# A change to a kernel

A Trainium2 kernel in Tile. Each change is traced through the code before it is run; then its result is given, and at the end why.

## The inputs

From the reference program:

~~~python
D_MODEL = 1024
BATCH = 1
SEQ = 1024
DEPTH = 1
N_MIXERS = 2
N_META = 16
FOX_HEADS = 16
FOX_HEAD_DIM = D_MODEL // FOX_HEADS
FOX_Q_BLOCK = 128
HGRN_EXPAND = 128
HGRN_HEADS = D_MODEL // HGRN_EXPAND
HGRN_DK = HGRN_EXPAND
HGRN_DV = D_MODEL // HGRN_HEADS
HGRN_CHUNK = 64
FFN_HIDDEN = -(-8 * D_MODEL // (3 * 256)) * 256
N_FOX = (DEPTH + N_MIXERS - 1) // N_MIXERS
N_HGRN = DEPTH // N_MIXERS
EPS = 1e-6
kernel_name = "fox_hgrn2_interleaved_meta_trunk"
_drawn_inputs = setup_inputs
def setup_inputs(seed: int = 0) -> dict:
    key = jax.random.key(seed)
    ks = jax.random.split(key, 18)
    D = D_MODEL
    nrm = lambda k, shape, fan: jax.random.normal(k, shape, jnp.float32) * fan ** -0.5
    gain = lambda k, shape: 1.0 + 0.02 * jax.random.normal(k, shape, jnp.float32)
    return {
        "x": jax.random.normal(ks[0], (BATCH, SEQ, D), jnp.float32),
        "meta_tokens": jax.random.normal(ks[1], (N_META, D), jnp.float32),
        "attn_norm": gain(ks[2], (DEPTH, D)),
        "ffn_norm": gain(ks[3], (DEPTH, D)),
        "final_norm": gain(ks[4], (D,)),
        "fox_w_in": nrm(ks[5], (N_FOX, D, 4 * D + FOX_HEADS), D),
        "fox_b_f": jax.random.uniform(ks[6], (N_FOX, FOX_HEADS), jnp.float32, 1.0, 4.0),
        "fox_q_norm": gain(ks[7], (N_FOX, FOX_HEAD_DIM)),
        "fox_k_norm": gain(ks[8], (N_FOX, FOX_HEAD_DIM)),
        "fox_w_out": nrm(ks[9], (N_FOX, D, D), D),
        "hgrn_w_in": nrm(ks[10], (N_HGRN, D, 4 * D), D),
        "hgrn_lower_bounds": 0.1 * jax.random.normal(ks[11], (DEPTH, D), jnp.float32),
        "hgrn_g_norm": gain(ks[12], (N_HGRN, HGRN_DV)),
        "hgrn_w_out": nrm(ks[13], (N_HGRN, D, D), D),
        "ffn_w_in": nrm(ks[14], (DEPTH, D, 2 * FFN_HIDDEN), D),
        "ffn_w_out": nrm(ks[15], (DEPTH, FFN_HIDDEN, D), FFN_HIDDEN),
    }
def setup_inputs(seed=0):
    import zlib
    import numpy as np
    out = dict(_drawn_inputs(seed))
    spreads = {}
    factors = {'meta_tokens': 3.561,
     'attn_norm': 8.0,
     'ffn_norm': 4.117,
     'final_norm': 2.873,
     'fox_q_norm': 8.0,
     'fox_k_norm': 8.0}
    for name, (base, spread) in spreads.items():
        noise = np.random.default_rng([zlib.crc32(name.encode()), seed]).standard_normal(out[name].shape)
        drawn = base * np.exp(spread * noise) if base else spread * noise
        out[name] = __import__('jax').numpy.asarray(drawn.astype(out[name].dtype))
    for name, factor in factors.items():
        out[name] = (out[name] * factor).astype(out[name].dtype)
    return out
~~~

## The kernel

This version passes the check below. Parts that the changes do not touch are left out, as marked.

~~~python
from contextlib import ExitStack
import concourse.bass as bass
import concourse.tile as tile
from concourse import bass_isa, mybir
from concourse._compat import with_exitstack
from concourse.masks import make_identity
F32 = mybir.dt.float32
F32R = mybir.dt.float32r
AF = mybir.ActivationFunctionType
ALU = mybir.AluOpType
AX = mybir.AxisListType
RED_MAX = bass_isa.ReduceOp.max
P = 128
D = 1024
L = 1040
META = 16
NK = 8
NT = 9
HID = 2816
NHT = HID // P
NHP = NHT // 2
EPS = 1e-6
NEG = -1.0e30
FILL = (0, 3, 6, 9)
ACT_SET = "natural_log_exp_and_others"
SILU_SET = "silu_and_others"
def f32v(ap):
    return ap.bitcast(F32)
@with_exitstack
def fox_block(ctx, tc, hT, hN, wqkvg, w0f, w0g, wo, w1, w2, g_attn, g_ffn, g_fin, g_q, g_k, b_f, out):
    nc = tc.nc
    PS = bass.MemoryType.PSUM
    cpool = ctx.enter_context(tc.tile_pool(name="cpool", bufs=1))
    dpool = ctx.enter_context(tc.tile_pool(name="dpool", bufs=1, space=bass.MemoryType.DRAM))
    nc.scalar.preload_act_table_set(ACT_SET)
    ident = cpool.tile([P, P], F32, tag="ident", name="ident")
    make_identity(nc, ident)
    epsb = cpool.tile([P, 1], F32, tag="epsb", name="epsb")
    nc.gpsimd.memset(epsb, EPS)
    gd = dpool.tile([NK, P, D], F32, tag="gd", name="gd")
    ogd = dpool.tile([NK - 1, P, D], F32, tag="ogd", name="ogd")
    rxd = dpool.tile([NT, P], F32, tag="rxd", name="rxd")
    hd = dpool.tile([NK, P, D], F32, tag="hd", name="hd")
    hnd = dpool.tile([4, P, D], F32, tag="hnd", name="hnd")
    gq_d = {
        n: dpool.tile([NHP, P, 512], F32, tag=f"q{n}", name=f"q{n}")
        for n in ("a11", "a12", "a22", "s1", "s2", "s3", "s4")
    }
    def rsqrt_newton(pool, y, v, shape, tag, tmp=None):
        y0, a = tmp or [pool.tile(shape, F32, tag=tag + u, name=tag + u) for u in ("y0", "a")]
        nc.scalar.activation(y0, v, AF.Ln, bias=epsb[: shape[0]], scale=1.0)
        nc.scalar.activation(y0, y0, AF.Exp, bias=0.0, scale=-0.5)
        nc.vector.tensor_tensor(a, y0, y0, ALU.mult)
        nc.vector.scalar_tensor_tensor(a, v, EPS, a, ALU.add, ALU.mult)
        nc.vector.tensor_scalar(a, a, -0.5, 1.5, ALU.mult, ALU.add)
        nc.vector.tensor_tensor(y, a, y0, ALU.mult)
    big = ctx.enter_context(tc.tile_pool(name="big", bufs=1))
    wp = ctx.enter_context(tc.tile_pool(name="wp", bufs=2))
    ap_ = ctx.enter_context(tc.tile_pool(name="ap", bufs=2))
    sm = ctx.enter_context(tc.tile_pool(name="sm", bufs=1))
    ps = ctx.enter_context(tc.tile_pool(name="ps", bufs=2, space=PS))
    BANKS = {'m': 4, 'S': 3, 'O': 1}
    def bank(tag, name):
        return ps.tile([P, 512], F32, tag=tag, name=name, bufs=BANKS[tag])
    gA = big.tile([P, NK], F32, tag="gA", name="gA")
    nc.sync.dma_start(gA, g_attn)
    def stage_w_k(p, k, w):
        n = 400 if p == 0 else 512
        raw = wp.tile([P, 512], F32, tag="wraw", name=f"wraw{p}_{k}", bufs=3)
        if p == 0:
            nc.sync.dma_start(raw[:, :n], w0f[k])
        else:
            nc.sync.dma_start(raw[:, :512], wqkvg[p - 1, k])
        wh = wp.tile([P, 512], F32R, tag="wh", name=f"wh{p}_{k}", bufs=8)
        wl = wp.tile([P, 512], F32R, tag="wl", name=f"wl{p}_{k}", bufs=8)
        nc.scalar.copy(wh[:, :n], raw[:, :n])
        eng = nc.gpsimd if p == 0 else nc.vector
        eng.tensor_tensor(wl[:, :n], raw[:, :n], f32v(wh[:, :n]), ALU.subtract)
        w[0].append(wh)
        w[1].append(wl)
    def stage_w(p):
        w = ([], [])
        for k in range(NK):
            stage_w_k(p, k, w)
        return w
    BUFS = {"sb": 10, "rm": 4, "raw": 4, "tmp": 4, "cmb": 6}
    NARROW = 3
    def t512(tag, name, dt=F32):
        return ap_.tile([P, 512], dt, tag=tag, name=name, bufs=BUFS[tag])
    xhb = big.tile([P, NK, D], F32R, tag="xh", name="xhb")
    xlb = big.tile([P, NK, D], F32R, tag="xl", name="xlb")
    xh = [xhb[:, k] for k in range(NK)]
    xl = [xlb[:, k] for k in range(NK)]
    xtail = big.tile([P, 48 * NK + 80], F32R, tag="xtail", name="xtail")
    nc.gpsimd.memset(f32v(xtail), 0.0)
    xlast = [xtail[:, 48 * k : 48 * k + P] for k in range(NK)]
    one = big.tile([P, 1], F32, tag="one", name="one")
    nc.gpsimd.memset(one, 1.0)
    pss = bank("O", "pss")
    xsum = ap_.tile([P, L], F32, tag="K", name="xsum", bufs=2)
    w0 = ([], [])
    for k in range(NK):
        if k == 0:
            stage_w_k(0, k, w0)
        xr = ap_.tile([P, L], F32, tag="VKV"[k % 3], name=f"xr{k}", bufs=2)
# ... lines 106 to 111 left out
        for cs in (slice(0, 512), slice(512, D)) if k == 0 else (slice(0, D),):
            nc.scalar.mul(xh[k][:, cs], xr[:, cs], g)
            nc.vector.scalar_tensor_tensor(xl[k][:, cs], xr[:, cs], g, f32v(xh[k][:, cs]), ALU.mult, ALU.subtract)
        th, tl = xlast[k][:, 0:16], xlast[k][:, 32:48]
        nc.vector.tensor_scalar(th, xr[:, D:L], g, None, ALU.mult)
        nc.vector.scalar_tensor_tensor(tl, xr[:, D:L], g, f32v(th), ALU.mult, ALU.subtract)
        if k == 0:
            nc.scalar.activation(xsum, xr, AF.Square, bias=0.0, scale=1.0)
        else:
            nc.scalar.activation(xr, xr, AF.Square, bias=0.0, scale=1.0)
            nc.vector.tensor_tensor(xsum, xsum, xr, ALU.add)
    gq = big.tile([P, 1], F32, tag="gq", name="gq")
    gk = big.tile([P, 1], F32, tag="gk", name="gk")
    nc.sync.dma_start(gq, g_q)
    nc.sync.dma_start(gk, g_k)
    gqk = big.tile([P, 1], F32, tag="gqk", name="gqk")
    nc.vector.tensor_scalar(gqk, gq, gk, 0.125, ALU.mult, ALU.mult)
    bfb = big.tile([P, 16], F32, tag="bfb", name="bfb")
    nc.sync.dma_start(bfb, b_f.partition_broadcast(P))
    for j in range(NT):
        cs = slice(D, L) if j == 0 else slice((j - 1) * P, j * P)
        nc.tensor.matmul(pss[: cs.stop - cs.start, j : j + 1], lhsT=xsum[:, cs], rhs=one, start=True, stop=True)
    vx = big.tile([P, NT], F32, tag="vx", name="vx")
    nc.gpsimd.memset(vx, 1.0)
    nc.vector.tensor_scalar(vx[:, 1:], pss[:, 1:NT], 1.0 / D, None, ALU.mult)
    nc.vector.tensor_scalar(vx[:META, 0:1], pss[:META, 0:1], 1.0 / D, None, ALU.mult)
    rx = big.tile([P, NT], F32, tag="rx", name="rx")
    rsqrt_newton(sm, rx, vx, [P, NT], "rx")
    rx2 = big.tile([P, NT], F32, tag="rx2", name="rx2")
    nc.vector.tensor_tensor(rx2, rx, rx, ALU.mult)
    nc.vector.tensor_scalar(rx2, rx2, 1.0 / 64.0, None, ALU.mult)
    fraw = t512("tmp", "fraw")[:, :144].rearrange("p (a b) -> p a b", a=NT)
    nbias = [big.tile([P, NT, 16], F32, tag=f"nb{c}", name=f"nb{c}") for c in range(2)]
    state = {}
    def proj_begin(p):
        st = state[p] = {}
        st["raw"] = [t512("raw", f"raw{p}_{t}").rearrange("p (j c) -> p j c", j=2) for t in range(4)]
        st["raw0"] = ap_.tile([P, P], F32, tag="raw0", name=f"raw0_{p}", bufs=1)
        st["V"] = ap_.tile([P, NT, P], F32, tag="V", name=f"V{p}", bufs=2)
        st["ssq"] = sm.tile([P, NT, 4], F32, tag="ssq", name=f"ssq{p}", bufs=2)
        nc.gpsimd.memset(st["ssq"], 1.0)
    def proj_mm(p, j, k, pj):
        cols = slice(P if j == 0 else 0, 400 if p == 0 else 384)
        wh, wl = (w[k][:, cols] for w in st_w[p])
        o = pj[:, cols]
        if j == 0:
            nc.tensor.matmul(o, lhsT=xlast[k], rhs=wh, start=(k == 0), stop=False)
            nc.tensor.matmul(o, lhsT=xlast[k], rhs=wl, start=False, stop=(k == NK - 1))
        else:
            sl = slice((j - 1) * P, j * P)
            nc.tensor.matmul(o, lhsT=xh[k][:, sl], rhs=wh, start=(k == 0), stop=False)
            nc.tensor.matmul(o, lhsT=xh[k][:, sl], rhs=wl, start=False, stop=False)
            nc.tensor.matmul(o, lhsT=xl[k][:, sl], rhs=wh, start=False, stop=(k == NK - 1))
    def proj_evac(p, j, pj):
        st = state[p]
        q0, heads, m = (P, slice(2, 4), META) if j == 0 else (0, slice(0, 4), P)
        src = pj
        if j == 0:
            n = 400 if p == 0 else 384
            src = t512("tmp", f"last{p}")[:META]
            nc.scalar.copy(src[:, P:n], pj[32:48, P:n])
            nc.vector.tensor_tensor(src[:, P:n], pj[:META, P:n], src[:, P:n], ALU.add)
        if p == 0:
            nc.vector.tensor_copy(fraw[:m, j, :], src[:m, 384:400])
        sq = t512("tmp", f"sq{p}_{j}")
        nc.scalar.activation(sq[:m, q0:256], src[:m, q0:256], AF.Square, bias=0.0, scale=1.0)
        raw = st["raw0"][:m] if j == 0 else st["raw"][(j - 1) // 2][:, (j - 1) % 2]
        nc.scalar.copy(raw, src[:m, q0:256])
        nc.vector.tensor_reduce(
            st["ssq"][:m, j, heads], sq[:m, q0:256].rearrange("p (h d) -> p h d", d=64), AX.X, ALU.add
        )
        if j == 0:
            nc.vector.tensor_scalar(st["V"][:m, 0], src[:m, 256:384], rx[:m, j : j + 1], None, ALU.mult)
        else:
            v = ap_.tile([P, P], F32, tag="vr", name=f"vr{p}_{j}", bufs=3)
            nc.vector.tensor_scalar(v, src[:, 256:384], rx[:, j : j + 1], None, ALU.mult)
            nc.sync.dma_start(st["V"][META:, j - 1], v[: P - META])
            nc.sync.dma_start(st["V"][:META, j], v[P - META :])
    def proj_unit(p, j):
        if j == 0:
            proj_begin(p)
        pj = bank("m", f"pj{p}_{j}")
        for k in range(NK):
            proj_mm(p, j, k, pj)
        proj_evac(p, j, pj)
    def forget_unit():
        z = t512("sb", "fz")[:, :144].rearrange("p (a b) -> p a b", a=NT)
        zm = t512("sb", "fzm")[:META, :16]
        nc.gpsimd.memset(z[:, 0], 30000.0)
        for o, j, n, k in ((zm.unsqueeze(1), slice(0, 1), META, 1), (z[:, 1:], slice(1, NT), P, 8)):
            nc.vector.tensor_tensor(o, fraw[:n, j], rx[:n, j].unsqueeze(2).broadcast_to([n, k, 16]), ALU.mult)
            nc.vector.tensor_tensor(o, o, bfb[:n].unsqueeze(1).broadcast_to([n, k, 16]), ALU.add)
        nc.sync.dma_start(z[P - META :, 0], zm)
        a = t512("sb", "fa")[:, :144].rearrange("p (a b) -> p a b", a=NT)
        nc.scalar.activation(a, z, AF.Abs, bias=0.0, scale=1.0)
        nc.scalar.activation(a, a, AF.Exp, bias=0.0, scale=-1.0)
        nc.scalar.activation(a, a, AF.Ln, bias=1.0, scale=1.0)
        lf = t512("sb", "flf")[:, :160].rearrange("p (a b) -> p a b", b=16)
        nc.gpsimd.memset(lf[:, NT], 0.0)
        nc.vector.scalar_tensor_tensor(lf[:, :NT], z, 0.0, a, ALU.min, ALU.subtract)
        pre = t512("sb", "fpre")[:, :144].rearrange("p (a b) -> p a b", a=NT)
        nc.vector.memset(pre[:, 0], 0.0)
        for j in range(1, NT):
            nc.vector.tensor_tensor(pre[:, j], pre[:, j - 1], lf[:, j - 1], ALU.add)
        ones = t512("sb", "ones")[:, :P]
# ... lines 217 to 233 left out
    def norm_unit(p, b):
        st = state[p]
        js = slice(5 * b, 5 + 4 * b)
        w = 5 - b
        tn = t512("tmp", f"nt{p}_{b}")
        v, r, *tn = (tn[:, 4 * w * q : 4 * w * q + 4 * w].rearrange("p (a b) -> p a b", b=4) for q in range(4))
        nc.vector.tensor_tensor(v, st["ssq"][:, js], rx2[:, js].unsqueeze(2).broadcast_to([P, w, 4]), ALU.mult)
        rsqrt_newton(None, r, v, [P, w, 4], "n", tn)
        nc.vector.tensor_tensor(r, r, rx[:, js].unsqueeze(2).broadcast_to([P, w, 4]), ALU.mult)
        for t in (2 * b, 2 * b + 1):
            o = st["raw"][t].rearrange("p j (h d) -> p (j h) d", h=4)
            rs = slice(1 - b + 2 * (t - 2 * b), 3 - b + 2 * (t - 2 * b))
            rr = r[:, rs].rearrange("p j h -> p (j h)").unsqueeze(2).broadcast_to([P, 8, 64])
            nc.vector.tensor_tensor(o, o, rr, ALU.mult)
        if b == 0:
            o = st["raw0"][:META].rearrange("p (h d) -> p h d", h=2)
            nc.vector.tensor_tensor(o, o, r[:META, 0, 2:4].unsqueeze(2).broadcast_to([META, 2, 64]), ALU.mult)
    def stack_unit(p, b):
        st = state[p]
        if b == 0:
            st["Q"] = [[None, None], [None, None]]
            st["K"] = [ap_.tile([P, L], F32R, tag="K", name=f"K{p}_{e}", bufs=2) for e in range(2)]
        def split(src, w, hi, lo, gain):
            if gain is not None:
                nc.scalar.mul(hi, src[:, :w], gain)
                nc.vector.scalar_tensor_tensor(lo, src[:, :w], gain, f32v(hi), ALU.mult, ALU.subtract)
            else:
                nc.scalar.copy(hi, src[:, :w])
                nc.vector.tensor_tensor(lo, src[:, :w], f32v(hi), ALU.subtract)
        def put_k(parts, pos):
            for e in range(2):
                for u in range(2):
                    nc.sync.dma_start(
                        f32v(st["K"][e][64 * u : 64 * u + 64, pos]), f32v(parts[u][64 * e : 64 * e + 64])
                    )
        def window(which):
            pt = bank("m", f"pt{'qk'[which]}{p}_{b}")
            for i in range(4):
                t = st["raw"][2 * b + i // 2][:, i % 2, which * P : (which + 1) * P]
                nc.tensor.transpose(pt[:, i * P : (i + 1) * P], t, ident)
            return pt
        pt = window(1)
        t = [t512("tmp", f"tk{p}_{b}_{u}", F32R) for u in range(2)]
        split(pt, 512, t[0], t[1], None)
        put_k(t, slice(META + 512 * b, META + 512 * b + 512))
        pt = window(0)
        t = [t512("tmp", f"tq{p}_{b}_{u}", F32R) for u in range(2)]
        split(pt, 512, t[0], t[1], gqk)
        for e in range(2):
            q = st["Q"][e][b] = ap_.tile(
                [P, D], F32R, tag="Q", name=f"Q{p}_{e}_{b}", bufs=4
            ).rearrange("p (u t) -> p u t", u=2)
            for v in range(2):
                for u in range(2):
                    nc.sync.dma_start(f32v(q[64 * v : 64 * v + 64, u]), f32v(t[u][64 * e : 64 * e + 64]))
        if b == 0:
            pt = bank("m", f"ptl{p}")
            nc.tensor.transpose(pt[:, :META], st["raw0"][:META], ident[:META, :META])
            t = [ap_.tile([P, META], F32R, tag=f"tl{u}", name=f"tl{p}_{u}") for u in range(2)]
            split(pt, META, t[0], t[1], None)
            put_k(t, slice(0, META))
    ones = cpool.tile([P, 64], F32, tag="ones", name="ones")
    nc.gpsimd.memset(ones, 1.0)
    def attn_scores(p, e, c):
        st = state[p]
        b = META + 512 * c
        js = [j for j in range(NT) if j * P < b + 512]
        head = 2 * p + e
        q, kk = st["Q"][e][c], st["K"][e]
        sts = []
        rm = t512("rm", f"rm{head}_{c}")
        for j in js:
            s = max(0, j * P - b)
            w = 512 - s
            n = P if w > META else META
            s0 = min(s, 256) if w > META else s
            psx = bank("S", f"S{head}_{c}_{j}")
            nc.tensor.matmul(psx[:n, s0:], lhsT=kk[:, j * P : j * P + n], rhs=q[:, 0, s0:], start=True, stop=False)
            nc.tensor.matmul(psx[:n, s0:], lhsT=kk[:, j * P : j * P + n], rhs=q[:, 1, s0:], start=False, stop=True)
            if w == 512:
                sj = t512("sb", f"sb{head}_{c}_{j}")
            else:
                sj = ap_.tile([P, w], F32, tag=f"S{w}", name=f"sb{head}_{c}_{j}", bufs=NARROW)
            sj = sj[:n]
            nc.scalar.activation(
                sj, psx[:n, s:], AF.Identity, bias=nbias[c][:n, j, head : head + 1], scale=1.0
            )
            t_end = min(512, j * P + P - b)
            if t_end > s:
                nc.gpsimd.affine_select(
                    out=sj[:, : t_end - s], in_=sj[:, : t_end - s], compare_op=ALU.is_ge, fill=NEG,
                    base=b + s - j * P, pattern=[[1, t_end - s]], channel_multiplier=-1,
                )
            sts.append((j, s, n, sj))
        s1, sj1 = sts[1][1], sts[1][3]
        nc.vector.tensor_tensor(rm[:, s1:], sts[0][3][:, s1:], sj1, ALU.max)
        if s1 > 0:
            nc.vector.tensor_copy(rm[:, :s1], sts[0][3][:, :s1])
        for j, s, n, sj in sts[2:]:
            nc.vector.tensor_tensor(rm[:n, s:], rm[:n, s:], sj, ALU.max)
        nc.gpsimd.partition_all_reduce(rm, rm, P, RED_MAX)
        st[e, c] = sts, rm
    def attn_exp(p, e, c):
        sts, mx = state[p][e, c]
        for j, s, n, sj in sts:
            nc.vector.tensor_tensor(sj, sj, mx[:n, s:], ALU.subtract)
            nc.scalar.activation(sj, sj, AF.Exp, bias=0.0, scale=1.0)
    def attn_out(p, c):
        st = state[p]
        po = bank("O", f"O{p}_{c}")
        nt = len(st[0, c][0])
        for i in range(nt):
            for e in range(2):
                j, s, n, sj = st[e, c][0][i]
                r = slice(64 * e, 64 * e + 64)
                nc.tensor.matmul(po[r, s:], lhsT=st["V"][:n, j, r], rhs=sj, start=(i == 0), stop=(i == nt - 1))
        o_t = t512("cmb", f"o{p}_{c}")
        nc.scalar.copy(o_t, po)
        for i in range(1, nt):
            for e in range(2):
                total = st[e, c][0][0][3]
                j, s, n, sj = st[e, c][0][i]
                nc.gpsimd.tensor_tensor(total[:n, s:], total[:n, s:], sj, ALU.add)
        pz = bank("O", f"Z{p}_{c}")
        for e in range(2):
            nc.tensor.matmul(
                pz[64 * e : 64 * e + 64], lhsT=ones, rhs=st[e, c][0][0][3], start=True, stop=True
            )
        s_t = t512("cmb", f"s{p}_{c}")
        nc.scalar.activation(s_t, pz, AF.Ln, bias=0.0, scale=1.0)
        st["o", c] = o_t, s_t
    def gate_unit(p):
        whs, wls = gate0 if p == 0 else st_w[p]
        gs = slice(0, P) if p == 0 else slice(384, 512)
        pgs = [bank("m", f"pg{p}_{hf}") for hf in range(2)]
        for k in range(NK):
            for hf in range(2):
                sl = slice(512 * hf, 512 * hf + 512)
                pg = pgs[hf]
                nc.tensor.matmul(pg, lhsT=whs[k][:, gs], rhs=xh[k][:, sl], start=(k == 0), stop=False)
                nc.tensor.matmul(pg, lhsT=whs[k][:, gs], rhs=xl[k][:, sl], start=False, stop=False)
                nc.tensor.matmul(pg, lhsT=wls[k][:, gs], rhs=xh[k][:, sl], start=False, stop=(k == NK - 1))
        for hf in range(2):
            cs = slice(512 * hf, 512 * hf + 512)
            g = t512("tmp", f"G{p}_{hf}")
            nc.sync.dma_start(g, rxd.rearrange("(o a) b -> o (a b)", o=1)[:, P : P + D][:, cs].partition_broadcast(P))
            nc.vector.tensor_tensor(g, pgs[hf], g, ALU.mult)
            nc.sync.dma_start(gd[p, :, cs], g)
    def combine_load(p, c):
        g = state[p]["g", c] = t512("cmb", f"cg{p}_{c}")
        nc.sync.dma_start(g, gd[p, :, 512 * c : 512 * c + 512])
        a = t512("tmp", f"Ga{p}_{c}")
        nc.scalar.activation(a, g, AF.Abs, bias=0.0, scale=1.0)
        nc.scalar.activation(a, a, AF.Exp, bias=0.0, scale=-1.0)
        nc.scalar.activation(a, a, AF.Ln, bias=1.0, scale=1.0)
        nc.vector.scalar_tensor_tensor(g, g, 0.0, a, ALU.min, ALU.subtract)
    def combine_unit(p, c):
        o_t, s_t = state[p]["o", c]
        g = state[p]["g", c]
        nc.vector.tensor_tensor(g, g, s_t, ALU.subtract)
        nc.scalar.activation(g, g, AF.Exp, bias=0.0, scale=1.0)
        nc.vector.tensor_tensor(o_t, o_t, g, ALU.mult)
        if p + 1 < NK:
            nc.sync.dma_start(ogd[p, :, 512 * c : 512 * c + 512], o_t)
    h1 = []
    def oproj(hf):
        cs = slice(512 * hf, 512 * hf + 512)
        ob = big.tile([P, NK, D], F32R, tag=("xh", "xl")[hf], name=f"ob{hf}")
        def raw_tile(name, src):
            raw = wp.tile([P, 512], F32, tag="wraw", name=name, bufs=3)
            nc.sync.dma_start(raw, src)
            return raw
        def stage_o(k):
            raw = state[k]["o", hf][0] if k == NK - 1 else raw_tile(f"ogr{hf}_{k}", ogd[k, :, cs])
            nc.scalar.copy(ob[:, k, :512], raw)
            nc.vector.tensor_tensor(ob[:, k, 512:1024], raw, f32v(ob[:, k, :512]), ALU.subtract)
        def stage_wo(dc, k):
            raw = raw_tile(f"wor{hf}_{dc}_{k}", wo[k][:, 512 * dc : 512 * dc + 512])
            hi = wp.tile([P, 512], F32R, tag="wh", name=f"woh{hf}_{dc}_{k}", bufs=8)
            lo = wp.tile([P, 512], F32R, tag="wl", name=f"wol{hf}_{dc}_{k}", bufs=8)
            nc.scalar.copy(hi, raw)
            eng = nc.gpsimd if hf == 0 else nc.vector
            eng.tensor_tensor(lo, raw, f32v(hi), ALU.subtract)
            return hi, lo
        def mm(acc, i, k, w, whole=False):
            first = k == 0 or (k == NK - 1 and not whole)
            last = k == NK - 1 or (k == NK - 2 and not whole)
            oh, ol = ob[:, k, i * P : (i + 1) * P], ob[:, k, 512 + i * P : 512 + (i + 1) * P]
            nc.tensor.matmul(acc, lhsT=oh, rhs=w[0], start=first, stop=False)
            nc.tensor.matmul(acc, lhsT=oh, rhs=w[1], start=False, stop=False)
            nc.tensor.matmul(acc, lhsT=ol, rhs=w[0], start=False, stop=last)
        def add(dc, i, acc, src):
            ds_ = slice(512 * dc, 512 * dc + 512)
            nc.vector.tensor_tensor(h1[4 * hf + i][:, ds_], acc, src[:, ds_], ALU.add)
        def acc_tile(n, dc, i):
            return bank("m", f"acc{n}{hf}_{dc}_{i}")
        for dc in range(2 - hf):
            accs = [acc_tile("a", dc, i) for i in range(4)]
            for k in range(NK - 1):
                if dc == 0:
                    stage_o(k)
                w = stage_wo(dc, k)
                for i in range(4):
                    mm(accs[i], i, k, w, hf == 1)
                if k + 2 < NK:
                    yield
            if dc == 0:
                for i in range(4 * hf, 4 * hf + 4):
                    h1.append(ap_.tile([P, D], F32, tag="QQQQVVKK"[i], name=f"h1_{i}", bufs=4 if i < 4 else 2))
                    nc.sync.dma_start(h1[i], hN[META + i * P : META + (i + 1) * P, :])
            if hf == 0:
                for i in range(4):
                    add(dc, i, accs[i], h1[i])
            yield
        stage_o(NK - 1)
        if hf == 1:
            w = stage_wo(0, NK - 1)
            for i in range(4):
                mm(accs[i], i, NK - 1, w, True)
                add(0, i, accs[i], h1[4 + i])
            w = [stage_wo(1, k) for k in range(NK)]
        else:
            w = [stage_wo(dc, NK - 1) for dc in range(2)]
        for i in range(4):
            for dc in range(hf, 2):
                acc = acc_tile("b", dc, i)
                for k in range(NK) if hf == 1 else (NK - 1,):
                    mm(acc, i, k, w[k] if hf == 1 else w[dc], hf == 1)
                add(dc, i, acc, h1[4 * hf + i])
            nc.sync.dma_start(hd[4 * hf + i], h1[4 * hf + i])
            yield i
    st_w = {0: w0}
    g0r = ap_.tile([P, D], F32, tag="Q", name="g0r", bufs=4)
    nc.sync.dma_start(g0r, w0g)
    g0h, g0l = (ap_.tile([P, D], F32R, tag="Q", name=f"g0{u}", bufs=4) for u in "hl")
    nc.scalar.copy(g0h, g0r)
    nc.gpsimd.tensor_tensor(g0l, g0r, f32v(g0h), ALU.subtract)
    gate0 = [[t[:, k * P : (k + 1) * P] for k in range(NK)] for t in (g0h, g0l)]
    proj_begin(0)
    n0 = 7
    pjs = [bank("mmmmSSS"[j], f"pj0_{j}") for j in range(n0)]
    for k in range(NK):
        for j in range(n0):
            proj_mm(0, j, k, pjs[j])
    for j in range(n0):
        proj_evac(0, j, pjs[j])
    for j in range(n0, NT):
        proj_unit(0, j)
    prx = bank("O", "prx")
    nc.tensor.transpose(prx[:NT, :P], rx, ident)
    rxr = t512("tmp", "rxr")[:NT, :P]
    nc.vector.tensor_copy(rxr, prx[:NT, :P])
    nc.sync.dma_start(rxd, rxr)
    first = "N0 N1 F G W T0 T1 S100"
    steady = "X00 S010 P0 P1 P2 P3 C11 X10 S001 P4 N0 P5 L0 O0 X01 S011 P6 P7 P8 N1 T0 C00 X11 S100 G O1 W T1 L1"
    before = "X00 S010 P0 P1 P2 C11 X10 S001 P3 P4 N0 O0 P5 L0 X01 S011 P6 P7 P8 N1 T0 C00 X11 S100 G W T1 O1 L1"
    final = "X00 S010 A03 C11 X10 S001 A03 O0 L0 X01 S011 A05 C00 X11 A07 O1 L1 C01"
    og = [oproj(0), oproj(1)]
    for p in range(-1, NK):
        for op, *a in (first if p < 0 else steady if p + 2 < NK else before if p + 1 < NK else final).split():
            a = [int(x) for x in a]
            if op == "X":
                attn_exp(p, *a)
            elif op == "S":
                if p + a[0] < NK:
                    attn_scores(p + a[0], *a[1:])
            elif op == "P":
                proj_unit(p + 1, *a)
            elif op == "N":
                norm_unit(p + 1, *a)
            elif op == "T":
                stack_unit(p + 1, *a)
            elif op == "F":
                forget_unit()
            elif op == "G":
                gate_unit(p + 1 - int(p + 1 == NK))
            elif op == "W":
                if p + 2 < NK:
                    st_w[p + 2] = stage_w(p + 2)
            elif op == "O":
                attn_out(p, *a)
            elif op == "L":
                combine_load(p, *a)
            elif op == "C":
                if p >= a[0]:
                    combine_unit(p - a[0], a[1])
            elif op == "A":
                for _ in range(a[1]):
                    next(og[a[0]])
    def gain_tiles(name, src):
        tiles = [t512("sb", f"{name}{c}") for c in range(2)]
        for c, t in enumerate(tiles):
            nc.sync.dma_start(t, src[512 * c : 512 * c + 512].partition_broadcast(P))
        return tiles
    gfb = gain_tiles("gf", g_ffn)
    def halves(h):
        return [(c, h[:, 512 * c : 512 * c + 512]) for c in range(2)]
    def inv_rms(i, h, tag):
        ss = sm.tile([P, 2], F32, tag="ss", name=f"{tag}ss{i}")
        for c, hc in halves(h):
            sq = t512("rm", f"{tag}sq{i}_{c}")
            nc.scalar.activation(sq, hc, AF.Square, bias=0.0, scale=1.0, accum_out=ss[:, c : c + 1])
        v = sm.tile([P, 1], F32, tag="sv", name=f"{tag}sv{i}")
        nc.vector.tensor_scalar(v, ss[:, 0:1], ss[:, 1:2], 1.0 / D, ALU.add, ALU.mult)
        r = sm.tile([P, 1], F32, tag="sr", name=f"{tag}sr{i}")
        rsqrt_newton(sm, r, v, [P, 1], "s")
        return r
    def pair_view(t):
        return t.rearrange("p a b -> p (a b)")[:, :8192].rearrange("p (o k u t) -> p o k u t", o=2, k=4, u=2)
    R = {}
    nput = [0]
    def put(name, j, src):
        nput[0] += 1
        tag = "SSSO"[nput[0] % 4]
        pt = bank(tag, f"pt{name}_{j}")
        for q in range(4):
            nc.tensor.transpose(pt[:, q * P : (q + 1) * P], src[:, q * P : (q + 1) * P], ident)
        pv = pt.rearrange("p (q t) -> p q t", q=4)
        for ks, hi, lo in R[name](slice(j * P, (j + 1) * P)):
            nc.scalar.copy(hi, pv[:, ks])
            nc.vector.tensor_tensor(lo, pv[:, ks], f32v(hi), ALU.subtract)
    def whole(v):
        return lambda ts: [(slice(0, 4), v[:, :, 0, ts], v[:, :, 1, ts])]
    def pieces(hi, lo, n):
        return lambda ts: [
            (slice(n * q, n * q + n), h[:, :, ts], l[:, :, ts]) for q, (h, l) in enumerate(zip(hi, lo))
        ]
    RB = {}
    def ffn_norm(i):
        r = inv_rms(i, h1[i], "f")
        for c, h in halves(h1[i]):
            nc.vector.scalar_tensor_tensor(h, h, r, gfb[c], ALU.mult, ALU.mult)
    def ffn_low(i):
        ffn_norm(i)
        nc.sync.dma_start(hnd[i], h1[i])
        for c, h in halves(h1[i]):
            put(("b11", "b21")[c], i, h)
    def ffn_high(i):
        j = i - 4
        low = []
        for c in range(2):
            t = wp.tile([P, 512], F32, tag="wraw", name=f"hl{j}_{c}", bufs=3)
# ... lines 576 to 578 left out
        (_, b12), (_, b22) = halves(h1[i])
        t2 = t512("rm", f"t2_{j}")
        eng = nc.vector if i == 7 else nc.gpsimd
        eng.tensor_tensor(low[0], b12, low[0], ALU.subtract)
        eng.tensor_tensor(t2, b22, low[0], ALU.subtract)
        eng.tensor_tensor(low[1], low[1], t2, ALU.subtract)
        eng.tensor_tensor(b12, b22, b12, ALU.subtract)
        return [("t1", j, low[0]), ("t2", j, t2), ("t4", j, low[1])]
    def ffn_high2(i):
        (_, t3), (_, b22) = halves(h1[i])
        put("b22", i - 4, b22)
        put("t3", i - 4, t3)
    def split(src, name):
        hi = wp.tile([P, 512], F32R, tag="wh", name=f"{name}h", bufs=8)
        lo = wp.tile([P, 512], F32R, tag="wl", name=f"{name}l", bufs=8)
        nc.scalar.copy(hi, src)
        nc.vector.tensor_tensor(lo, src, f32v(hi), ALU.subtract)
        return hi, lo
    def prod(t, n, s, op):
        pp = bank("m", f"f{n}_{t}")
        for k in range(4):
            ks = slice(k * P, (k + 1) * P)
            bh, bl = RB[op](k)
            nc.tensor.matmul(pp, lhsT=s[0][:, ks], rhs=bh, start=(k == 0), stop=False)
            nc.tensor.matmul(pp, lhsT=s[0][:, ks], rhs=bl, start=False, stop=False)
            nc.tensor.matmul(pp, lhsT=s[1][:, ks], rhs=bh, start=False, stop=(k == 3))
        return pp
    tt = nc.vector.tensor_tensor
    def ffn1_early(t):
        x1, c11 = (t512("cmb", f"wa{t}_{c}") for c in range(2))
        for c, r in enumerate((x1, c11)):
            nc.sync.dma_start(r, w1[t, 0, :, 512 * c : 512 * c + 512])
        p1 = prod(t, 1, split(x1, f"a11_{t}"), "b11")
        nc.scalar.copy(x1, p1)
        p2 = prod(t, 2, split(c11, f"a12_{t}"), "b21")
        tt(c11, p2, x1, ALU.add)
        return x1, c11
    def ffn1_load(t):
        av = ap_.tile([P, 2, 512], F32, tag="V", name=f"av{t}", bufs=2)
        a11 = t512("rm", f"a11r{t}")
        ak = ap_.tile([P, 2, 512], F32, tag="K", name=f"ak{t}", bufs=2)
        nc.sync.dma_start(a11, w1[t, 0, :, :512])
        nc.sync.dma_start(av, w1[t, 1].rearrange("p (a b) -> p a b", a=2))
        nc.sync.dma_start(ak[:, 0], w1[t, 0, :, 512:])
        return a11, av, ak
    def ffn1(t, raw, early):
# ... lines 625 to 627 left out
        s1 = t512("rm", f"s1_{t}")
# ... lines 629 to 641 left out
        u2 = wp.tile([P, 512], F32, tag="wraw", name=f"u2_{t}", bufs=3)
# ... lines 643 to 661 left out
        nc.scalar.activation(u2, u2, AF.Silu, bias=0.0, scale=1.0)
# ... lines 663 to 668 left out
        def put_out(n, v):
            nc.sync.dma_start(gq_d[n][h], v)
# ... lines 671 to 687 left out
    bb = pair_view(big.tile([P, NK, D], F32R, tag="xh", name="bb"))
    tq = [
        ap_.tile([P, D], F32R, tag="Q", name=f"t4_{n}", bufs=4).rearrange("p (k t) -> p k t", k=2) for n in range(4)
# ... lines 691 to 702 left out
    bc = pair_view(big.tile([P, NK, D], F32R, tag="xl", name="bc"))
# ... lines 704 to 713 left out
    early = {t: ffn1_early(t) for t in order1[:3]}
    raw = ffn1_load(order1[0])
    made = {}
    for n, t in enumerate(order1):
        nxt = ffn1_load(order1[n + 1]) if n + 1 < NHT else None
        made[t] = ffn1(t, raw, early.get(t))
        raw = nxt
        if t >= NHP:
            hidden_sums(t - NHP, *made[t - NHP], *made[t])
    tc.keep_in_program_order(nc.scalar.preload_act_table_set(ACT_SET))
    spare = {}
    def block(tag, name):
        if tag in ("V", "K"):
            if not spare.get(tag):
                t = ap_.tile([P, 2, 512], F32, tag=tag, name=name, bufs=2)
                spare[tag] = [t[:, 0], t[:, 1]]
            return spare[tag].pop(0)
        return t512(tag, name)
    w11 = [block(g, f"w11_{h}") for h, g in enumerate(["raw"] * 4 + ["tmp"] * 4 + ["V"] * 3)]
    w21 = [block(g, f"w21_{h}") for h, g in enumerate(["sb"] * 8 + ["K"] * 3)]
    wide = {
        g: big.tile([P, 16, 512], F32, tag=g, name=f"w2{g}")[:, :, :512] for g in ("xh", "xl")
    }
    w12, w22 = ([wide[g][:, h] for h in range(NHP)] for g in ("xh", "xl"))
    x1 = [t512("cmb", f"x1q{i}") for i in range(4)]
    u3 = [wide["xl"][:, NHP + i] for i in range(4)]
    c11, p5 = (
        [v for n in range(2) for v in (lambda t: (t[:, 0], t[:, 1]))(
            ap_.tile([P, 2, 512], F32, tag="Q", name=f"{m}_{n}", bufs=4))]
# ... lines 743 to 748 left out
    def load_w(blocks, o, d):
        def go(h):
            def load():
                nc.sync.dma_start(blocks[h], w2[h + NHP * o, :, 512 * d : 512 * d + 512])
            if queued:
                with tc.issue_after(queued[-1].ins):
                    load()
            else:
                load()
        return go
    nprod = [0]
    def banks(name):
        nprod[0] += 1
        tags = ("SSSO", "mmmm")[nprod[0] % 2]
        return [bank(g, f"y{name}_{n}") for n, g in enumerate(tags)]
    def left(name, h):
        g = t512("rm", f"g{name}_{h}")
        queued.append(nc.sync.dma_start(g, gq_d[name][h]))
        return split(g, f"g{name}_{h}")
    def mm(o, i, h, g, w):
        sl = slice(i * P, (i + 1) * P)
        nc.tensor.matmul(o, lhsT=g[0][:, sl], rhs=w[0], start=(h == 0), stop=False)
        nc.tensor.matmul(o, lhsT=g[0][:, sl], rhs=w[1], start=False, stop=False)
        nc.tensor.matmul(o, lhsT=g[1][:, sl], rhs=w[0], start=False, stop=(h == NHP - 1))
    def prod2(name, n, blocks, upto=NHP, ahead=None, after=None):
        py = banks(n)
        for h in range(upto):
            g = left(name, h)
            if ahead is not None:
                ahead(h)
            w = split(blocks[h], f"w{n}_{h}")
            for i in range(4):
                mm(py[i], i, h, g, w)
            if after is not None:
                after(h)
        return py
    wt = nc.gpsimd.tensor_tensor
    rt = nc.gpsimd.tensor_tensor
    def residual(dst, i, c):
        t = wp.tile([P, 512], F32, tag="wraw", name=f"hr{i}_{c}", bufs=3)
        nc.sync.dma_start(t, hd[i, :, 512 * c : 512 * c + 512])
        rt(dst, dst, t, ALU.add)
    def square_sum(ss, c, h, name):
        sq = t512("rm", name)
        nc.scalar.activation(sq, h, AF.Square, bias=0.0, scale=1.0, accum_out=ss[:, c : c + 1])
    def sums(i, n):
        shape = [P, NT, 4] if n > 1 else [P, 8]
        t = sm.tile(shape, F32, tag="ssq" if n > 1 else ("ss", "sv", "sr", "sy0")[i], name=f"oss{i}{n}", bufs=2 if n > 1 else 1)
        if n > 1:
            t = t.rearrange("p a b -> p (a b)")
        return t
    def inv(ss, n):
        v, r, *tmp = (ss[:, (2 + q) * n : (3 + q) * n] for q in range(4))
        nc.vector.tensor_tensor(v, ss[:, :n], ss[:, n : 2 * n], ALU.add)
        nc.vector.tensor_scalar(v, v, 1.0 / D, None, ALU.mult)
        rsqrt_newton(None, r, v, [P, n], "", tmp)
        return r
    def finish(i, c, h, other, r):
        nc.vector.scalar_tensor_tensor(h, h, r, gob[c], ALU.mult, ALU.mult)
        nc.scalar.mul(other, other, r)
        for d, t in ((c, h), (1 - c, other)):
            nc.sync.dma_start(out[i * P : (i + 1) * P, 512 * d : 512 * d + 512], t)
    first = load_w(w11, 0, 0)
    second = load_w(w21, 1, 0)
    for h in range(2):
        first(h)
    def load_first(h):
        if h + 2 < NHP:
            first(h + 2)
        second(h)
# ... lines 819 to 825 left out
    def to_t1(h):
        wt(w11[h], w12[h], w11[h], ALU.subtract)
        load_w(w22, 1, 1)(h)
# ... lines 829 to 831 left out
    def to_t23(h):
        wt(w11[h], w22[h], w11[h], ALU.subtract)
        wt(w12[h], w22[h], w12[h], ALU.subtract)
# ... lines 835 to 838 left out
    def to_t4(h):
        wt(w21[h], w21[h], w11[h], ALU.subtract)
# ... lines 841 to 852 left out
    TM = 8
    y = prod2("a22", 4, w21, upto=NHP - TM)
    gs, ws = [], []
    his = big.tile([P, 16, 512], F32R, tag="xh", name="t4h")[:, :, :512]
# ... lines 857 to 860 left out
        hi = his[:, n]
# ... lines 862 to 883 left out
def kernel(**inputs):
# ... lines 885 to 915 left out
    aps = {
        n: nc.dram_tensor(n, a.shape, mybir.dt.from_np(a.dtype), kind="ExternalInput").ap()
        for n, a in arrays.items()
    }
    out = nc.dram_tensor("out", (D, D), F32, kind="ExternalOutput").ap()
# ... lines 921 to 925 left out
~~~

## The check

Each version is built for the chip and then run in the instruction-level simulator with its race detector on. The run must end, and the outputs must be finite and agree with the reference within bounds. A version can fail by a data race, a semaphore race, a deadlock, NaN or inf, wrong values, a read of memory that it has not written, or a refusal by the build. The simulator fills memory that was never written with NaN and refuses most reads of bytes that still belong to an earlier tile. Tile gives a tile its slot at its first write; tiles of one tag take their slots in the order in which the code first writes them, while other ready work may be reordered; a deadlock over slots is found when the kernel is built.

## Change 1, to the kernel above

~~~diff
--- before.py
+++ after.py
@@ -1,7 +1,7 @@
 from contextlib import ExitStack
 import concourse.bass as bass
 import concourse.tile as tile
-from concourse import bass_isa, mybir
+from concourse import mybir
 from concourse._compat import with_exitstack
 from concourse.masks import make_identity
 F32 = mybir.dt.float32
@@ -9,7 +9,6 @@
 AF = mybir.ActivationFunctionType
 ALU = mybir.AluOpType
 AX = mybir.AxisListType
-RED_MAX = bass_isa.ReduceOp.max
 P = 128
 D = 1024
 L = 1040
@@ -59,7 +58,7 @@
     ap_ = ctx.enter_context(tc.tile_pool(name="ap", bufs=2))
     sm = ctx.enter_context(tc.tile_pool(name="sm", bufs=1))
     ps = ctx.enter_context(tc.tile_pool(name="ps", bufs=2, space=PS))
-    BANKS = {'m': 4, 'S': 3, 'O': 1}
+    BANKS = {'m': 4, 'S': 2, 'M': 1, 'O': 1}
     def bank(tag, name):
         return ps.tile([P, 512], F32, tag=tag, name=name, bufs=BANKS[tag])
     gA = big.tile([P, NK], F32, tag="gA", name="gA")
@@ -143,6 +142,7 @@
     fraw = t512("tmp", "fraw")[:, :144].rearrange("p (a b) -> p a b", a=NT)
     nbias = [big.tile([P, NT, 16], F32, tag=f"nb{c}", name=f"nb{c}") for c in range(2)]
     state = {}
+    last_mm = [None]
     def proj_begin(p):
         st = state[p] = {}
         st["raw"] = [t512("raw", f"raw{p}_{t}").rearrange("p (j c) -> p j c", j=2) for t in range(4)]
@@ -161,7 +161,7 @@
             sl = slice((j - 1) * P, j * P)
             nc.tensor.matmul(o, lhsT=xh[k][:, sl], rhs=wh, start=(k == 0), stop=False)
             nc.tensor.matmul(o, lhsT=xh[k][:, sl], rhs=wl, start=False, stop=False)
-            nc.tensor.matmul(o, lhsT=xl[k][:, sl], rhs=wh, start=False, stop=(k == NK - 1))
+            last_mm[0] = nc.tensor.matmul(o, lhsT=xl[k][:, sl], rhs=wh, start=False, stop=(k == NK - 1))
     def proj_evac(p, j, pj):
         st = state[p]
         q0, heads, m = (P, slice(2, 4), META) if j == 0 else (0, slice(0, 4), P)
@@ -292,8 +292,6 @@
             t = [ap_.tile([P, META], F32R, tag=f"tl{u}", name=f"tl{p}_{u}") for u in range(2)]
             split(pt, META, t[0], t[1], None)
             put_k(t, slice(0, META))
-    ones = cpool.tile([P, 64], F32, tag="ones", name="ones")
-    nc.gpsimd.memset(ones, 1.0)
     def attn_scores(p, e, c):
         st = state[p]
         b = META + 512 * c
@@ -331,8 +329,19 @@
             nc.vector.tensor_copy(rm[:, :s1], sts[0][3][:, :s1])
         for j, s, n, sj in sts[2:]:
             nc.vector.tensor_tensor(rm[:n, s:], rm[:n, s:], sj, ALU.max)
-        nc.gpsimd.partition_all_reduce(rm, rm, P, RED_MAX)
         st[e, c] = sts, rm
+    def attn_max(p, e, c):
+        st = state[p]
+        sts, rm = st[e, c]
+        pm = bank("M", f"pm{p}_{e}_{c}")
+        for i in range(4):
+            nc.tensor.transpose(pm[:, i * P : (i + 1) * P], rm[:, i * P : (i + 1) * P], ident)
+        mc = sm.tile([P, 4], F32, tag="mc", name=f"mc{p}_{e}_{c}", bufs=2)
+        nc.vector.tensor_reduce(mc, pm.rearrange("p (i k) -> p i k", i=4), AX.X, ALU.max)
+        pb = bank("M", f"pb{p}_{e}_{c}")
+        for i in range(4):
+            nc.tensor.transpose(pb[:, i * P : (i + 1) * P], mc[:, i : i + 1].broadcast_to([P, P]), ident)
+        st[e, c] = sts, pb
     def attn_exp(p, e, c):
         sts, mx = state[p][e, c]
         for j, s, n, sj in sts:
@@ -349,19 +358,27 @@
                 nc.tensor.matmul(po[r, s:], lhsT=st["V"][:n, j, r], rhs=sj, start=(i == 0), stop=(i == nt - 1))
         o_t = t512("cmb", f"o{p}_{c}")
         nc.scalar.copy(o_t, po)
-        for i in range(1, nt):
+        total = st["t", c] = [t512("cmb", f"t{p}_{c}_{e}") for e in range(2)]
+        for e in range(2):
+            tiles = st[e, c][0]
+            first, s1 = tiles[0][3], tiles[1][1]
+            if s1 > 0:
+                nc.gpsimd.tensor_copy(total[e][:, :s1], first[:, :s1])
+            for i, (j, s, n, sj) in enumerate(tiles[1:]):
+                src = total[e] if i else first
+                nc.gpsimd.tensor_tensor(total[e][:n, s:], src[:n, s:], sj, ALU.add)
+        st["o", c] = o_t
+    def attn_sum(p, c):
+        st = state[p]
+        total = st["t", c]
+        pz = bank("M", f"Z{p}_{c}")
+        with tc.issue_after(last_mm[0].ins):
             for e in range(2):
-                total = st[e, c][0][0][3]
-                j, s, n, sj = st[e, c][0][i]
-                nc.gpsimd.tensor_tensor(total[:n, s:], total[:n, s:], sj, ALU.add)
-        pz = bank("O", f"Z{p}_{c}")
-        for e in range(2):
-            nc.tensor.matmul(
-                pz[64 * e : 64 * e + 64], lhsT=ones, rhs=st[e, c][0][0][3], start=True, stop=True
-            )
-        s_t = t512("cmb", f"s{p}_{c}")
-        nc.scalar.activation(s_t, pz, AF.Ln, bias=0.0, scale=1.0)
-        st["o", c] = o_t, s_t
+                nc.tensor.matmul(
+                    pz[64 * e : 64 * e + 64], lhsT=one.broadcast_to([P, 64]), rhs=total[e], start=True, stop=True
+                )
+        nc.scalar.activation(total[0], pz, AF.Ln, bias=0.0, scale=1.0)
+        st["o", c] = st["o", c], total[0]
     def gate_unit(p):
         whs, wls = gate0 if p == 0 else st_w[p]
         gs = slice(0, P) if p == 0 else slice(384, 512)
@@ -412,8 +429,7 @@
             hi = wp.tile([P, 512], F32R, tag="wh", name=f"woh{hf}_{dc}_{k}", bufs=8)
             lo = wp.tile([P, 512], F32R, tag="wl", name=f"wol{hf}_{dc}_{k}", bufs=8)
             nc.scalar.copy(hi, raw)
-            eng = nc.gpsimd if hf == 0 else nc.vector
-            eng.tensor_tensor(lo, raw, f32v(hi), ALU.subtract)
+            nc.vector.tensor_tensor(lo, raw, f32v(hi), ALU.subtract)
             return hi, lo
         def mm(acc, i, k, w, whole=False):
             first = k == 0 or (k == NK - 1 and not whole)
@@ -421,7 +437,7 @@
             oh, ol = ob[:, k, i * P : (i + 1) * P], ob[:, k, 512 + i * P : 512 + (i + 1) * P]
             nc.tensor.matmul(acc, lhsT=oh, rhs=w[0], start=first, stop=False)
             nc.tensor.matmul(acc, lhsT=oh, rhs=w[1], start=False, stop=False)
-            nc.tensor.matmul(acc, lhsT=ol, rhs=w[0], start=False, stop=last)
+            last_mm[0] = nc.tensor.matmul(acc, lhsT=ol, rhs=w[0], start=False, stop=last)
         def add(dc, i, acc, src):
             ds_ = slice(512 * dc, 512 * dc + 512)
             nc.vector.tensor_tensor(h1[4 * hf + i][:, ds_], acc, src[:, ds_], ALU.add)
@@ -471,7 +487,7 @@
     gate0 = [[t[:, k * P : (k + 1) * P] for k in range(NK)] for t in (g0h, g0l)]
     proj_begin(0)
     n0 = 7
-    pjs = [bank("mmmmSSS"[j], f"pj0_{j}") for j in range(n0)]
+    pjs = [bank("mmmmSSM"[j], f"pj0_{j}") for j in range(n0)]
     for k in range(NK):
         for j in range(n0):
             proj_mm(0, j, k, pjs[j])
@@ -485,9 +501,9 @@
     nc.vector.tensor_copy(rxr, prx[:NT, :P])
     nc.sync.dma_start(rxd, rxr)
     first = "N0 N1 F G W T0 T1 S100"
-    steady = "X00 S010 P0 P1 P2 P3 C11 X10 S001 P4 N0 P5 L0 O0 X01 S011 P6 P7 P8 N1 T0 C00 X11 S100 G O1 W T1 L1"
-    before = "X00 S010 P0 P1 P2 C11 X10 S001 P3 P4 N0 O0 P5 L0 X01 S011 P6 P7 P8 N1 T0 C00 X11 S100 G W T1 O1 L1"
-    final = "X00 S010 A03 C11 X10 S001 A03 O0 L0 X01 S011 A05 C00 X11 A07 O1 L1 C01"
+    steady = "M00 X00 S010 P0 P1 Z11 P2 P3 C11 M10 X10 S001 P4 N0 P5 L0 O0 M01 X01 S011 P6 P7 P8 Z00 N1 T0 C00 M11 X11 S100 G O1 W T1 L1"
+    before = "M00 X00 S010 P0 P1 Z11 P2 C11 M10 X10 S001 P3 P4 N0 O0 P5 L0 M01 X01 S011 P6 P7 P8 Z00 N1 T0 C00 M11 X11 S100 G W T1 O1 L1"
+    final = "M00 X00 S010 A03 Z11 C11 M10 X10 S001 A03 O0 L0 M01 X01 S011 A05 Z00 C00 M11 X11 A07 O1 L1 Z01 C01"
     og = [oproj(0), oproj(1)]
     for p in range(-1, NK):
         for op, *a in (first if p < 0 else steady if p + 2 < NK else before if p + 1 < NK else final).split():
@@ -499,6 +515,11 @@
                     attn_scores(p + a[0], *a[1:])
             elif op == "P":
                 proj_unit(p + 1, *a)
+            elif op == "M":
+                attn_max(p, *a)
+            elif op == "Z":
+                if p >= a[0]:
+                    attn_sum(p - a[0], a[1])
             elif op == "N":
                 norm_unit(p + 1, *a)
             elif op == "T":
@@ -544,7 +565,7 @@
     nput = [0]
     def put(name, j, src):
         nput[0] += 1
-        tag = "SSSO"[nput[0] % 4]
+        tag = "SSMO"[nput[0] % 4]
         pt = bank(tag, f"pt{name}_{j}")
         for q in range(4):
             nc.tensor.transpose(pt[:, q * P : (q + 1) * P], src[:, q * P : (q + 1) * P], ident)
@@ -759,7 +780,7 @@
     nprod = [0]
     def banks(name):
         nprod[0] += 1
-        tags = ("SSSO", "mmmm")[nprod[0] % 2]
+        tags = ("SSMO", "mmmm")[nprod[0] % 2]
         return [bank(g, f"y{name}_{n}") for n, g in enumerate(tags)]
     def left(name, h):
         g = t512("rm", f"g{name}_{h}")
~~~

### Trace

1. Diff in order.
   - `RED_MAX` and the `bass_isa` import go.
   - `BANKS` becomes m4, S2, M1, O1.
   - `last_mm` is added and set in `proj_mm` and in oproj's `mm`.
   - The cpool tile `ones` goes.
   - `partition_all_reduce` is replaced by `attn_max` (bank M, sm tag `mc`).
   - `attn_out` sums into two new `cmb` tiles. `attn_sum` takes the Z matmuls (bank M), under `issue_after`, and the Ln.
   - `stage_wo`'s subtraction is always on Vector.
   - `pjs`, `put` and `banks` use M in place of the third S.
   - The op strings gain M and Z ops.

2. PSUM total: 4+2+1+1 = 8 banks of 2 KiB, the whole of PSUM. `"mmmmSSM"` takes 4, 2 and 1 banks, each within its tag. `"SSMO"` does the same in `banks`. `put` takes one bank at a time. Users of S in left-out lines of forget_unit and elsewhere cannot be judged.

3. Does `attn_max` compute the same maximum? `pm[k, i*P+m] = rm[m, i*P+k]`. The reduce over the last axis gives `mc[k,i] = max_m rm[m, i*P+k]`. The second transpose has input `in[k,m] = mc[k,i]` for all m, so `pb[m, i*P+k] = mc[k,i]`. Every partition m holds the maximum of column i*128+k, in the layout that `mx[:n, s:]` reads. NEG entries are finite, so no 0·inf arises. Any rounding would be shared by all rows of a column and cancels against Z.

4. Is all of `rm` written before the transposes? For c=0, b=16 and j=1 gives s1=112. The max covers 112:512 and the copy covers 0:112, on 128 rows. For c=1, b=528 and s1=0, so one max covers all. `pm` is then full in its four quarters and so is `pb`. Closed.

5. Operand legality. `attn_exp`'s `tensor_tensor(sj, sj, mx[:n, s:])` now has one SBUF and one PSUM input on VectorE. The Trainium skill's PSUM page permits at most one PSUM tensor input there, so it fits. The reduce reads `pm` on Vector. Pool touches only SBUF: `tensor_copy` and adds on `sj`, `first`, `total`. The stationary `one.broadcast_to([P, 64])` is fp32 with step 0 in the free dimension; partitions come from dim 0, which still steps one row. The `mc` broadcast has the same shape of pattern. `one` was memset at the start in `big`, whose tag has no later tile in the printed lines.

6. Bank M, one slot. Order: pj0_6, then for p=0 pm, pb (M00), pm, pb (M10), pm, pb (M01), Z00, pm, pb (M11); for p=1 pm, pb (M00), Z11, and so on. `pb` needs `pm` released: the reduce into `mc` is its last reader, and `pb`'s input is `mc`, so the chain runs forward. `pb` is last read by the X op that directly follows each M op. No Z stands between an M and its X. No loop.

7. Can `issue_after(last_mm[0].ins)` close a cycle or meet None? The first Z that runs is Z00 at p=0, after P8, and P1 to P8 set it (j=0 does not, j≥1 does). Z11 at p≥1 follows P1's matmuls. Do those need Z11? They need `m` banks, `st_w`, and evacuation through `raw`, `tmp` and `V`. V{p+1} takes the slot of V{p-1}, freed by `attn_out(p-1, 1)`'s po matmuls, not by Z. At p=7, Z11 follows three steps of oproj(0), which need `ogd[0..2]`, `wo` and the xh slot; none is behind Z11. Z00 there follows step 11; the h1_0..3 tiles take Q slots whose readers, up to S011, are already past. The edge always points backwards.

8. `cmb`, 6 slots, now four tiles per (p,c): o, t0, t1, cg. Middle trip of steady: C11 frees all four of (p-1,1); L0 and O0 take four; O1 then asks for three, so the last, t1, may wait for Z00, which precedes O1 in code. Z00 needs t0 and t1 of c=0, P8's matmuls and bank M, none needing O1. At the end, `state[7]["o",0][0]` is read by `stage_o(7)`: oproj(0) yields 7+7 before it, the A ops make 3+3+5=11 calls and A07 crosses 14, so it is read before O1. 4+4 never has to be live together.

9. Does waiting for cmb starve `sb`? S001 and S011 hold 5+5 = 10 sb tiles, and S100 wants an eleventh before O1 in code. That tile waits for the adds of O1, which now need t0/t1 slots. The one not yet free comes from Z00, whose ancestors include P8 and O0, not S100. S100's PSUM tile sits in S, while po uses O. S at two slots therefore blocks only later scores. No cycle found.

10. Sums: c=0 copies `first[:, :112]`, then adds `first[:n,112:]+sj`, later trips use `total`. Last trip j=4: s=496, n=16. c=1: i=0 writes all 512 columns from first; the last is j=8, s=496, n=16. Every element is written before being read. The Pool copy covers columns disjoint from the first add, and both precede the matmul through Tile's dependencies. `nc.scalar.activation(total[0], pz, ...)` overwrites total[0] after matmul e=0 read it; pz comes from both matmuls, which orders it. The two Z matmuls use partitions 0-63 and 64-127, different quadrants, so each `start=True` clears only its own bits.

11. Names and order: `st["o", c]` is a bare tile until `attn_sum` makes it a pair. C11 follows Z11, C00 follows Z00, C01 follows Z01, with equal guards (`p >= a[0]`). `stage_o` takes `[0]` after Z00; for hf=1 the printed A ops only drive og[0], and the string ends with Z01 C01. `forget_unit` has its own `ones`. In space, 256 bytes of `ones` go and two tiles of 16 bytes before padding come. The `stage_wo` move only changes which engine writes `lo`.

12. Weighing: nothing printed fails. The riskiest access is `pb` in the single M bank held across Vector's reads, closed by each M being followed directly by its X. The next is the cmb pressure, closed by Z00 and C00 preceding O1. The remaining doubt lies in unseen users of S and in zero-step PE operands. The forecast is a pass.

Verdict before the run: it passes the check (chance of passing: 83 in 100).

### Result

The version passed the check. It also gave the right result on a Trainium2 chip.

## Why change 1 passed

A near version deadlocked:

~~~text
DeadlockException: Deadlock detected!
Tile S1_1_5_1323 (needed by I-1324, InstMatmult from kernel.py::309) is waiting for a slot of tag 'S' of pool 'ps' (bufs=2); all of that tag's slots are held by S1_1_3_1310, S1_1_4_1315.
Tile sb1_1_3_1313 (needed by I-1314, InstActivation from kernel.py::316) is waiting for a slot of tag 'sb' of pool 'ap' (bufs=10); all of that tag's slots are held by sb0_0_0_825, sb0_1_0_1093, sb0_1_1_1098, sb0_1_2_1103, sb0_1_3_1108, sb0_1_4_1113, sb1_0_0_893, sb1_1_0_1298, sb1_1_1_1303, sb1_1_2_1308.
[cut]
~~~

From that version to this one:

~~~diff
--- before.py
+++ after.py
@@ -359,21 +359,25 @@
         o_t = t512("cmb", f"o{p}_{c}")
         nc.scalar.copy(o_t, po)
-        for i in range(1, nt):
-            for e in range(2):
-                total = st[e, c][0][0][3]
-                j, s, n, sj = st[e, c][0][i]
-                nc.gpsimd.tensor_tensor(total[:n, s:], total[:n, s:], sj, ALU.add)
+        total = st["t", c] = [t512("cmb", f"t{p}_{c}_{e}") for e in range(2)]
+        for e in range(2):
+            tiles = st[e, c][0]
+            first, s1 = tiles[0][3], tiles[1][1]
+            if s1 > 0:
+                nc.gpsimd.tensor_copy(total[e][:, :s1], first[:, :s1])
+            for i, (j, s, n, sj) in enumerate(tiles[1:]):
+                src = total[e] if i else first
+                nc.gpsimd.tensor_tensor(total[e][:n, s:], src[:n, s:], sj, ALU.add)
         st["o", c] = o_t
     def attn_sum(p, c):
         st = state[p]
-        pz = bank("S", f"Z{p}_{c}")
+        total = st["t", c]
+        pz = bank("M", f"Z{p}_{c}")
         with tc.issue_after(last_mm[0].ins):
             for e in range(2):
                 nc.tensor.matmul(
-                    pz[64 * e : 64 * e + 64], lhsT=one.broadcast_to([P, 64]), rhs=st[e, c][0][0][3], start=True, stop=True
+                    pz[64 * e : 64 * e + 64], lhsT=one.broadcast_to([P, 64]), rhs=total[e], start=True, stop=True
                 )
-        s_t = t512("cmb", f"s{p}_{c}")
-        nc.scalar.activation(s_t, pz, AF.Ln, bias=0.0, scale=1.0)
-        st["o", c] = st["o", c], s_t
+        nc.scalar.activation(total[0], pz, AF.Ln, bias=0.0, scale=1.0)
+        st["o", c] = st["o", c], total[0]
     def gate_unit(p):
         whs, wls = gate0 if p == 0 else st_w[p]
~~~

It could most easily have broken at the ten `sb` slots. With c=1, five tiles per head are full width (j=0 to 4), so S001 and S011 need all ten. Both c=0 `first` tiles must therefore be free before S011 completes.

In the near version the Pool sums went into `st[e, c][0][0][3]`, and `attn_sum` read that tile in the Z matmul. Z00 stands after S011 and P8, and its bank came from tag `S`. The message shows `sb0_0_0_825` and `sb1_0_0_893` still held, beside five `sb0_1_*` and three `sb1_1_*` tiles: ten. `sb1_1_3_1313` waits, so `S1_1_3_1310` and `S1_1_4_1315` are not evacuated and `S1_1_5_1323` waits. Z00 would free the two, but its `S` bank comes later in the tag's order. That last link is likely; the message does not print Z's wait.

Now `total = st["t", c] = [t512("cmb", ...)]` takes the sums. The last reads of `first` are O0's PE matmuls and Pool copy or add, before S011. `pz = bank("M", ...)` also removes the queue behind `S`. Which of the two edits alone suffices is not run. The deciding rule, first writes of one tag in code order, is a stated Tile rule; the held slots come from the message.

The trace in hindsight. Step 9 is the deciding one, but it reaches the reason only in part. It counts "5+5 = 10 sb tiles" and follows the eleventh tile of S100, yet never says that O0 must release both c=0 `first` tiles before S011. Step 12 ranks `pb` as riskiest, while the near run failed on `sb` and `S`. Recounted: 7+7 yields, 11 calls before A07 and 18 in all; 4+3 `cmb` tiles against 6 slots; s=496 and n=16 on both last trips. The pass settles the doubts about zero-step PE operands and unseen users of `S`, which steps 2 and 12 left to unseen lines or open; the chip run gave the right result too.

To carry over. When a tile's last read moves to a later operation, count the slots of its tag, and of the PSUM tag that read needs, at every operation now in between. Here the sum kept in a scarce score tile moved to another tag, and the bank of the matmul that reads it moved too.
